# A change to a kernel

A Trainium2 kernel in Tile for eight cores. Each change is traced through the code before it is run; then its result is given, and at the end why.

## The inputs

From the reference program:

~~~python
D_MODEL = 1024
BATCH = 1
SEQ = 256
DEPTH = 2
N_MIXERS = 2
N_CONV_LAYERS = (DEPTH + 1) // 2
N_DELTA_LAYERS = DEPTH // 2
RMS_EPS = 1e-6
LN_EPS = 1e-5
CONV_WIDTH = 31
N_HEADS = 8
HEAD_DIM = D_MODEL // N_HEADS
KEY_DIM = N_HEADS * HEAD_DIM
VAL_DIM = N_HEADS * HEAD_DIM
QKV_DIM = 2 * KEY_DIM + VAL_DIM
N_DIRS = 2
IN_PROJ_DIM = QKV_DIM + VAL_DIM + 2 * N_DIRS * N_HEADS
SHORT_CONV = 5
CHUNK = 64
D_FF = ((8 * D_MODEL // 3 + 127) // 128) * 128
N_EXPERTS = 8
TOP_K = 2
D_FF_EXPERT = 7 * D_MODEL // 2
kernel_name = "hybrid_conformer_gdn_moe_encoder"
~~~

The reference program's inputs, by name, type and shape, before any split over the cores:

~~~text
x: bfloat16 [1, 256, 1024]
mix_norm: bfloat16 [2, 1024]
ffn_norm: bfloat16 [2, 1024]
cf_pw1_w: bfloat16 [1, 1024, 2048]
cf_pw1_b: bfloat16 [1, 2048]
cf_dw_w: bfloat16 [1, 31, 1024]
cf_dw_b: bfloat16 [1, 1024]
cf_ln_g: bfloat16 [1, 1024]
cf_ln_b: bfloat16 [1, 1024]
cf_pw2_w: bfloat16 [1, 1024, 1024]
cf_pw2_b: bfloat16 [1, 1024]
ffn_w_gate: bfloat16 [1, 1024, 2816]
ffn_w_up: bfloat16 [1, 1024, 2816]
ffn_w_down: bfloat16 [1, 2816, 1024]
gdn_w_in: bfloat16 [1, 1024, 4128]
gdn_conv_w: bfloat16 [1, 5, 3072]
gdn_a_log: bfloat16 [1, 2, 8]
gdn_dt_bias: bfloat16 [1, 2, 8]
gdn_o_norm: bfloat16 [1, 128]
gdn_w_out: bfloat16 [1, 1024, 1024]
moe_router: bfloat16 [1, 1024, 8]
moe_w_gate: bfloat16 [1, 8, 1024, 3584]
moe_w_up: bfloat16 [1, 8, 1024, 3584]
moe_w_down: bfloat16 [1, 8, 3584, 1024]
final_norm: bfloat16 [1024]
~~~

## The kernel

This version passes the check below. Parts that the changes do not touch are left out, as marked.

~~~python
import numpy as np
from concourse import mybir
import concourse.bass as bass
BF = mybir.dt.bfloat16
F32 = mybir.dt.float32
FR = mybir.dt.float32r
HF = mybir.dt.float16
AF = mybir.ActivationFunctionType
OP = mybir.AluOpType
AX = mybir.AxisListType
ALL8 = ("core_a", "core_b", "hbm")
G = [list(range(8))]
P = 128
# ... lines 14 to 27 left out
F32C = ("identf",)
FIRST = ("ident", "ones")
def _consts():
    p = np.arange(P)[:, None]
    f = np.arange(P)[None, :]
    mats = {
        "ident": (p == f),
        "ones": np.ones((P, P)),
        "identf": (p == f),
# ... lines 37 to 46 left out
    arr = [np.concatenate([np.asarray(mats[n], np.float32) for n in grp], axis=1)
# ... lines 48 to 57 left out
def kernel(tc, ins, outs):
    nc = tc.nc
    V, S, T, GP, SY = nc.vector, nc.scalar, nc.tensor, nc.gpsimd, nc.sync
# ... lines 61 to 66 left out
    es = ExitStack()
    with es:
        cp = es.enter_context(tc.sbuf_pool(name="cp", bufs=1))
        wl = es.enter_context(tc.sbuf_pool(name="wl", bufs=1))
        ac = es.enter_context(tc.sbuf_pool(name="ac", bufs=1))
        pp_cm = tc.psum_pool(name="pp", bufs=8)
        pp = pp_cm.__enter__()
        psum = {"pool": pp}
        mid_cm = tc.sbuf_pool(name="mid", bufs=1, side="right")
        mid = mid_cm.__enter__()
        early = tc.sbuf_pool(name="early", bufs=1)
        ew = early.__enter__()
        def dep(a, b, sync=True):
            tc.add_manual_dep(a.ins, b.ins.name,
                              mybir.DependencyInfo(mybir.DependencyClass.Sync if sync else mybir.DependencyClass.NoSync,
                                                   mybir.DependencyReason.DATA), reason="order")
        act = {"set": None, "last": None, "anchor": None}
        def table(name):
            if act["set"] == name:
                return
            ld = S.preload_act_table_set(name)
            if act["last"] is not None:
                dep(ld, act["last"], False)
            act.update(set=name, last=ld, anchor=ld)
        LNE, SIL = "natural_log_exp_and_others", "silu_and_others"
        def actf(name, **kw):
            table(name)
            i = S.activation(**kw)
            if act["anchor"] is not None:
                dep(i, act["last"], False)
            act["last"] = i
# ... lines 98 to 100 left out
        def bulk(fn, us):
            bulkq.append((fn, us))
        def issue(us, anchor):
            while bulkq and us > 0:
                fn, t = bulkq.pop(0)
                i = fn()
                if anchor is not None:
                    dep(i, anchor)
                us -= t
        def bank(name, dt=F32):
            return psum["pool"].tile([P, 512 if dt == F32 else 1024], dt, name=name, tag="b")
        wz = cp.tile([P, 512], BF, name="wz")
        V.memset(wz[:], 0.0)
        def keep_warm(n, after):
            ps = bank("warm")
            for _ in range(n):
                dep(T.matmul(ps[:], lhsT=wz[:, 0:P], rhs=wz[:], start=True, stop=True), after, False)
        def allgather(dst, src):
            with tc.collective(replica_groups=G, shared_outs=[dst], sems=1) as cc:
                (r,) = cc.sems
                cc.remote_dma_broadcast_einops(dst, src, remote_sem=r, repeat="R p f -> S p R f")
                cc.wait_inc(r, 16, acquire=[dst])
        def alltoall(dst, src):
            with tc.collective(replica_groups=G, shared_outs=[dst], sems=1) as cc:
                (r,) = cc.sems
                cc.remote_dma_broadcast_einops(dst, src, remote_sem=r, rearrange="R p S f -> S p R f")
                cc.wait_inc(r, 16, acquire=[dst])
        C = {}
        ctile = {}
        grp = ([n for n in names if n in F32C], FIRST, [n for n in names if n not in F32C + FIRST])
        def load_consts(w, eng):
            cst = cp.tile([P, len(grp[w]) * P], F32 if w == 0 else BF, name="cst%d" % w)
            eng.dma_start(out=cst[:], in_=cdram[w][:, :])
            for i, n in enumerate(grp[w]):
                C[n] = cst[:, i * P:(i + 1) * P]
        rows = cp.tile([P, P], BF, name="rows")
        V.memset(rows[:], 0.0)
        rows_a = cp.tile([33, P], BF, name="rows_a")
        rows_m = cp.tile([16, P], BF, name="rows_m")
        rows_n = cp.tile([24, P], BF, name="rows_n")
        def k8(ap):
            return ap.rearrange("l (k p) -> (l k) p", p=P)
        xs = ew.tile([32, 1024], BF, name="xs")
        SY.dma_start(out=xs[:], in_=ins["x"][0])
        load_consts(1, SY)
        SY.dma_start(out=rows_m[:], in_=k8(ins["mix_norm"][:, :]))
        SY.dma_start(out=rows_a[0:31, :], in_=ins["cf_dw_w"][0])
        GP.dma_start(out=rows[64:65, :], in_=ins["cf_dw_b"][:, :])
        GP.dma_start(out=rows[32:40, :], in_=k8(ins["cf_ln_g"][:, :]))
        GP.dma_start(out=rows[40:48, :], in_=k8(ins["cf_ln_b"][:, :]))
        GP.dma_start(out=rows[48:56, :], in_=k8(ins["cf_pw2_b"][:, :]))
        GP.dma_start(out=rows[113:114, :], in_=ins["gdn_o_norm"][:, :])
        pid = nc.partition_id()
# ... lines 154 to 160 stand in the diff
        selp = cp.tile([8, 4], HF, name="selp")
        SY.dma_start(out=selp[:], in_=sdram[:, bass.ds((pid % 2) * 4, 4)])
        iotah = cp.tile([P, 256], HF, name="iotah")
        SY.dma_start(out=iotah[:], in_=idram[:, :])
        rows3 = cp.tile([15, P], BF, name="rows3")
        for j in range(3):
            SY.dma_start(out=rows3[5 * j:5 * j + 5, :],
                         in_=ins["gdn_conv_w"][0][:, bass.ds(pid * P + j * 1024, P)])
        identb, onesb = C["ident"], C["ones"]
        cols = cp.tile([P, P], F32, name="cols")
        nrm = cp.tile([P, 40], F32, name="nrm")
        identh = cp.tile([P, P], HF, name="identh")
        ident256 = cp.tile([P, P], BF, name="ident256")
        onesm = cp.tile([P, P], BF, name="onesm")
        epsb = cp.tile([P, 4], F32, name="epsb")
        for i, v in enumerate((1024.0 * 1e-6, 1e-5, 1e-6, 1.0)):
            V.memset(epsb[:, i:i + 1], v)
        pw2 = ew.tile([P, 8, 1024], BF, name="pw2")
        pw2v = ins["cf_pw2_w"][0].rearrange("(k p) n -> p k n", p=P)
        fg = ew.tile([P, 8, 352], BF, name="fg")
        fu = ew.tile([P, 8, 352], BF, name="fu")
        fd = ew.tile([P, 3, 1024], BF, name="fd")
        FK = (128, 128, 96)
        win = mid.tile([P, 8, 4, P], BF, name="win")
        winv = ins["gdn_w_in"][0].rearrange("(k p) n -> p k n", p=P)
        wg = mid.tile([P, 8, 32], BF, name="wg")
        al = cp.tile([P, 2], BF, name="al")
        dtb = cp.tile([P, 2], BF, name="dtb")
        rt = cp.tile([P, 8, 8], BF, name="rt")
        wout = mid.tile([P, 8, 1024], BF, name="wout")
# ... lines 191 to 196 stand in the diff
            v = ins[n][0].rearrange("(k p) n -> p k n", p=P)
            for k in range(0, 8, 4):
                bulk(dma(t[:, k:k + 4, :], v[:, k:k + 4, :]), 1.1)
        for k in range(3):
            bulk(dma(fd[:FK[k], k, :], ins["ffn_w_down"][0, k * P:k * P + FK[k], :]), 0.75)
        bulk(dma(wg[:], winv[:, :, 4096:4128]), 0.2)
        bulk(dma(al[:], ins["gdn_a_log"][0].rearrange("d h -> (d h)").partition_broadcast(P)), 0.05)
        bulk(dma(dtb[:], ins["gdn_dt_bias"][0].rearrange("d h -> (d h)").partition_broadcast(P)), 0.05)
        bulk(dma(rt[:], ins["moe_router"][0].rearrange("(k p) e -> p k e", p=P)), 0.1)
        for w in (0, 2):
            cst = cp.tile([P, len(grp[w]) * P], F32 if w == 0 else BF, name="cst%d" % w)
            for i, n in enumerate(grp[w]):
                C[n] = cst[:, i * P:(i + 1) * P]
            bulk(dma(cst[:], cdram[w][:, :]), 0.6)
        for j in (1, 0, 2, 3):
            bulk(dma(win[:, :, j, :], winv[:, :, bass.ds(pid * P + j * 1024, P)]), 1.6)
        MW = {}
        def load_moe(pool, e, which, tag=None, into=None):
            name = "m%s%d" % (which, e)
            if which == "d":
                t = into or pool.tile([P, 7, 1024], BF, name=name, tag=tag or name)
                v = ins["moe_w_down"][0, e].rearrange("(k p) n -> p k n", p=P)
                pieces = [(dma(t[:, k:k + 2, :], v[:, k:k + 2, :]), 1.6) for k in (0, 2, 4)] + [(dma(t[:, 6, :], v[:, 6, :]), 0.8)]
            else:
                t = into or pool.tile([P, 8, 896], BF, name=name, tag=tag or name)
                v = ins["moe_w_gate" if which == "g" else "moe_w_up"][0, e].rearrange("(k p) n -> p k n", p=P)
                pieces = [(dma(t[:, k:k + 2, :], v[:, k:k + 2, :]), 1.4) for k in range(0, 8, 2)]
# ... lines 224 to 226 left out
        for k in range(0, 8, 2):
            bulk(dma(wout[:, k:k + 2, :], woutv[:, k:k + 2, :]), 1.6)
# ... lines 229 to 235 left out
        V.tensor_scalar(out=nrm[:, 0:16], in0=nrp[:, 0:16], scalar1=32.0, scalar2=None, op0=OP.mult)
# ... lines 237 to 243 left out
        def rms_stats(xt, tag):
            sq = ac.tile([P, 8, 32], BF, name="sq" + tag, tag="sq")
            S.activation(out=sq[:], in_=xt[:], func=AF.Square)
            ps = bank("st" + tag)
            for k in range(8):
                mm = T.matmul(ps[:, 0:32], lhsT=onesb[:], rhs=sq[:, k, :], start=(k == 0), stop=(k == 7))
            keep_warm(7, mm)
            r = ac.tile([P, 32], F32, name="r" + tag, tag="r")
            V_r(r[:], ps[:, 0:32], 0)
            return r
        last = {}
        def rmsnorm(xt, g0, tag, dt=HF):
            xg = ac.tile([P, 8, 32], F32, name="xg" + tag, tag="xg")
            V.tensor_tensor(out=xg[:], in0=xt[:], in1=nrm[:, g0:g0 + 8].unsqueeze(2).to_broadcast([P, 8, 32]), op=OP.mult)
            if tag == "0":
                V.tensor_copy(cols_a[:], nrp[:, 16:49])
            r = rms_stats(xt, tag)
            h = ac.tile([P, 8, 32], dt, name="h" + tag, tag="h")
            last["h"] = V.tensor_tensor(out=h[:], in0=xg[:], in1=r[:].unsqueeze(1).to_broadcast([P, 8, 32]), op=OP.mult)
            return h
        def gather_h(h, tag):
            ha = ac.tile([P, 8, 256], HF, name="ha" + tag, tag="ha", bufs=2)
            allgather(ha[:], h[:].rearrange("p a b -> p (a b)"))
            return ha[:].rearrange("p r (k t) -> p r k t", k=8)
        def hk(ha, k, t0=0, t1=8):
            return ha[:, t0:t1, k, :]
# ... lines 270 to 276 stand in the diff
        ba = ew.tile([P, 1], F32, name="ba")
        V.tensor_scalar(out=ba[:], in0=cols_a[:, 31:32], scalar1=2.0 ** -7, scalar2=None, op0=OP.mult)
        colp = bank("colp", BF)
        up = ew.tile([P, 256 + 30], HF, name="up")
        V.memset(up[:], 0.0)
        diag = ew.tile([P, 31, P], BF, name="diag")
        for k in range(31):
            if k % 5 < 3:
                dg = V.tensor_scalar(out=diag[:, k, :], in0=identb[:], scalar1=cols_a[:, k:k + 1], scalar2=None, op0=OP.mult)
                dep(dg, last["h"], False)
            else:
                S.activation(out=diag[:, k, :], in_=identb[:], func=AF.Copy, scale=cols_a[:, k:k + 1])
        pa, pbk = bank("pa"), bank("pbk")
        for k in range(8):
            mm = T.matmul(pbk[:, 0:256], lhsT=pw1[:, k, P:256], rhs=hk(ha, k), start=(k == 0), stop=(k == 7))
        for k in range(8):
            mm = T.matmul(pa[:, 0:256], lhsT=pw1[:, k, 0:P], rhs=hk(ha, k), start=(k == 0), stop=(k == 7))
        keep_warm(3, mm)
        table(SIL)
        sg = ew.tile([P, 256], F32, name="sg", tag="sg")
        actf(SIL, out=sg[:], in_=pbk[:, 0:256], func=AF.Tanh, bias=hb[:], scale=0.5)
        ua = ew.tile([P, 256], F32, name="ua", tag="cv")
        V.tensor_scalar(out=ua[:], in0=pa[:, 0:256], scalar1=2.0 ** -7, scalar2=ba[:], op0=OP.mult, op1=OP.add)
        upi = V.scalar_tensor_tensor(out=up[:, 15:271], in0=sg[:], scalar=1.0, in1=ua[:], op0=OP.add, op1=OP.mult)
        dep(T.transpose(colp[:, 0:P], rows[:], identb[:]), mm, False)
        T.transpose(colp[:, P:P + 24], rows_n[:], identb[0:24, 0:24])
        dep(V.tensor_copy(cols[:], colp[:, 0:P]), upi, False)
        V.tensor_scalar(out=nrm[:, 16:40], in0=colp[:, P:P + 24], scalar1=32.0, scalar2=None, op0=OP.mult)
        pc = bank("pc")
        for k in range(31):
            mm = T.matmul(pc[:, 0:256], lhsT=diag[:, k, :], rhs=up[:, k:k + 256], start=(k == 0), stop=(k == 30))
        keep_warm(6, mm)
# ... lines 309 to 313 left out
        issue(8, cvi)
        table(LNE)
        V.tensor_copy(cr[:, :, 0:32], crx[:])
        S.activation(out=cr[:, :, 32:64], in_=crx[:], func=AF.Square)
        pst = bank("pst")
        for k in range(8):
            mm = T.matmul(pst[:, 0:64], lhsT=onesm[:], rhs=cr[:, k, :], start=(k == 0), stop=(k == 7))
        keep_warm(8, mm)
        msq = ew.tile([P, 32], F32, name="msq")
        S.activation(out=msq[:], in_=pst[:, 0:32], func=AF.Square)
        var = ew.tile([P, 32], F32, name="var")
        V.tensor_tensor(out=var[:], in0=pst[:, 32:64], in1=msq[:], op=OP.subtract)
        V.tensor_scalar(out=var[:], in0=var[:], scalar1=0.0, scalar2=None, op0=OP.max)
# ... lines 327 to 334 left out
        V.tensor_tensor(out=ln[:], in0=crx[:], in1=b8(pst[:, 0:32]), op=OP.subtract)
        V.tensor_tensor(out=ln[:], in0=ln[:], in1=bt(cols[:, 32:40]), op=OP.mult)
        V.tensor_tensor(out=ln[:], in0=ln[:], in1=b8(rstd[:]), op=OP.mult)
        V.tensor_tensor(out=ln[:], in0=ln[:], in1=bt(cols[:, 40:48]), op=OP.add)
# ... lines 339 to 342 left out
        V.tensor_tensor(out=xb0[:], in0=x0[:], in1=bt(cols[:, 48:56]), op=OP.add)
        def sq_matmul(w, rhs_of_k, name, base, xn, scale=None):
            ps = bank(name)
            for m in range(8):
                for k in range(8):
                    mm = T.matmul(ps[:, m * 32:(m + 1) * 32], lhsT=w[:, k, m * P:(m + 1) * P], rhs=rhs_of_k(k), start=(k == 0), stop=(k == 7))
            keep_warm(2, mm)
            v = ps[:, 0:256].rearrange("p (m t) -> p m t", m=8)
            if scale is None:
# ... lines 352 to 364 left out
        ha = gather_h(h1, "1")
        issue(10, last["h"])
        hf = ew.tile([P, 3, 256], HF, name="hf")
        for m in range(3):
            M = FK[m]
            pg, pu = bank("pg%d" % m), bank("pu%d" % m)
            for k in range(8):
                mm = T.matmul(pg[:M, 0:256], lhsT=fg[:, k, m * P:m * P + M], rhs=hk(ha, k), start=(k == 0), stop=(k == 7))
            for k in range(8):
                T.matmul(pu[:M, 0:256], lhsT=fu[:, k, m * P:m * P + M], rhs=hk(ha, k), start=(k == 0), stop=(k == 7))
# ... lines 375 to 380 left out
        V.tensor_scalar(out=ident256[:], in0=identb[:], scalar1=256.0, scalar2=None, op0=OP.mult)
        V.tensor_copy(identh[:], identb[:])
        def reduce_send(banks_of, tag, pre, win_us, rcv=None):
            snd = ac.tile([P, 8, 8, 32], HF, name="snd" + tag, tag="ha", bufs=2)
            for d2 in range(4):
                ps = banks_of(d2)
                for j in range(2):
                    d = d2 * 2 + j
                    src = ps[:, j * 256:(j + 1) * 256].rearrange("p (s t) -> p s t", s=8)
                    if j:
                        sn = V.tensor_scalar(out=snd[:, :, d, :], in0=src, scalar1=pre, scalar2=None, op0=OP.mult)
                    else:
                        S.activation(out=snd[:, :, d, :], in_=src, func=AF.Copy, scale=pre)
            rcv = rcv or ac.tile([P, 8, 256], HF, name="rcv" + tag, tag="ha", bufs=2)
            alltoall(rcv[:], snd[:].rearrange("p s a b -> p s (a b)"))
            issue(win_us, sn)
            return rcv
        def reduce_sum(rcv, xprev, tag, xn=None):
            ps = bank("sum" + tag)
            for r in range(8):
                mm = T.matmul(ps[:, 0:256], lhsT=ident256[:], rhs=rcv[:, r, :], start=(r == 0), stop=(r == 7))
            keep_warm(2, mm)
            xn = xn or ac.tile([P, 8, 32], F32, name="xn" + tag, tag="xn", bufs=2)
            V.tensor_tensor(out=xn[:], in0=ps[:, 0:256].rearrange("p (a b) -> p a b", a=8), in1=xprev[:], op=OP.add)
            return xn
        fdn = [bank("fdn%d" % i) for i in range(4)]
        for ks in ((0, 1), (2,)):
            for d in range(8):
                for k in ks:
                    mm = T.matmul(fdn[d // 2][:, (d % 2) * 256:(d % 2 + 1) * 256], lhsT=fd[:FK[k], k, d * P:(d + 1) * P], rhs=hf[:FK[k], k, :],
                             start=(k == 0 and d % 2 == 0), stop=(k == 2), skip_group_check=True)
        keep_warm(9, mm)
        x2 = reduce_sum(reduce_send(lambda d2: fdn[d2], "f", 2.0 ** -2, 3), x1, "f")
        early.__exit__(None, None, None)
        wl2 = es.enter_context(tc.sbuf_pool(name="wl2", bufs=1))
        bulkq += load_moe(wl2, 2, "u")
        gdn_cm = tc.sbuf_pool(name="gdn", bufs=1, side="right")
        gd = gdn_cm.__enter__()
        h2 = rmsnorm(x2, 8, "2")
        ha = gather_h(h2, "2")
        issue(34, last["h"])
# ... lines 422 to 427 left out
        uf, ub = C["uf"], C["ub"]
# ... lines 429 to 431 left out
        V.tensor_copy(wsel[:], wg[:, :, bass.ds(pid, 4, step=8)])
# ... lines 433 to 435 left out
        def proj(w, name, m=P):
            ps = bank(name)
            r = []
            for k in range(8):
                r.append(T.matmul(ps[:m, 0:256], lhsT=w(k), rhs=hk(ha, k), start=(k == 0), stop=(k == 7)))
            return ps, r[0]
        gps4, first_mm = proj(lambda k: wsel[:, k, :], "gps4", 4)
        g4 = gd.tile([4, 256], F32, name="g4")
        S.copy(g4[:], gps4[:4, 0:256])
        gtps = bank("gtps")
        for c in range(2):
            T.transpose(gtps[:, c * 4:(c + 1) * 4], g4[:, c * P:(c + 1) * P], C["identf"][0:4, 0:4])
        kps, _ = proj(lambda k: win[:, k, 1, :], "kps")
# ... lines 449 to 451 left out
        V.tensor_tensor(out=ya[:], in0=gt[:, :, 2:4], in1=dtb[:].unsqueeze(1).to_broadcast([P, 2, 2]), op=OP.add)
        yn = gd.tile([P, 2, 2], F32, name="yn")
        V.scalar_tensor_tensor(out=yn[:], in0=ya[:], scalar=-1.0, in1=ya[:], op0=OP.mult, op1=OP.min)
# ... lines 455 to 459 left out
        V.scalar_tensor_tensor(out=ya[:], in0=ya[:], scalar=0.0, in1=yl[:], op0=OP.max, op1=OP.add)
        la = gd.tile([P, 2, 2], F32, name="la")
        V.scalar_tensor_tensor(out=la[:], in0=ya[:], scalar=-1.0, in1=ea[:].unsqueeze(1).to_broadcast([P, 2, 2]), op0=OP.mult, op1=OP.mult)
# ... lines 463 to 465 left out
        V.tensor_tensor(out=lal[:], in0=la[:], in1=lah[:], op=OP.subtract)
        cc = [gd.tile([P, 256], HF, name="cc%d" % j) for j in range(3)]
        def shortconv(j, ps):
            V.tensor_scalar(out=pd[j][:, 2:258], in0=ps[:, 0:256], scalar1=0.25, scalar2=None, op0=OP.mult)
# ... lines 470 to 472 left out
            th = gd.tile([P, 256], F32, name="th%d" % j, tag="th", bufs=2)
# ... lines 474 to 482 left out
        qps, _ = proj(lambda k: win[:, k, 0, :], "qps")
# ... lines 484 to 489 left out
        V.tensor_scalar(out=nb[:], in0=b4, scalar1=-0.5, scalar2=-0.5, op0=OP.mult, op1=OP.add)
# ... lines 491 to 502 left out
        V.tensor_scalar(out=ngc[:], in0=gc[:, 0:4], scalar1=-1.0, scalar2=None, op0=OP.mult)
        def gtile(name, tag=None, bufs=None):
            return gd.tile([P, 4, P], HF, name=name, tag=tag or name, **({"bufs": bufs} if bufs else {}))
# ... lines 506 to 508 left out
        for n, ms, et in (("a", ("maf", "mab"), e1), ("b", ("mbf", "mbb"), e2)):
            ps = bank("grow" + n)
            for p_, (d, c) in enumerate(POS):
                reg = ps[:, p_ * P:(p_ + 1) * P]
                for i, l in enumerate((lah, lal)):
                    T.matmul(reg, lhsT=l[:, c, d:d + 1].to_broadcast([P, P]), rhs=(uf, ub)[d], start=(i == 0), stop=False)
                T.matmul(reg, lhsT=identh[:], rhs=C[ms[d]], start=False, stop=True)
            if n == "a":
                sumsq(0, 1)
            for p_ in range(4):
                sy = SYS[p_]
                actf(EXT, out=et[:, p_, :], in_=ps[:, p_ * P:(p_ + 1) * P], func=AF.Exp, scale=-1.0 if n == "a" else 1.0,
                     bias=(gc if n == "a" else ngc)[:, sy:sy + 1])
        nbr = bank("nbr")
        for p_ in range(4):
            sy = SYS[p_]
            T.matmul(nbr[:, p_ * P:(p_ + 1) * P], lhsT=nbh[:, sy:sy + 1].to_broadcast([P, P]), rhs=identh[:], start=True, stop=True)
# ... lines 526 to 529 left out
        def l2norm(j, src):
            js = slice(2 * j, 2 * j + 2)
            V.tensor_scalar(out=ssv[:, js], in0=ssp[:, js], scalar1=0.25e-6, scalar2=None, op0=OP.add)
            GP.tensor_tensor(out=rr[:, js], in0=ssv[:, js], in1=mhalf[:, js], op=OP.pow)
            V.tensor_tensor(out=rh[:, js], in0=rr[:, js], in1=qsc[:, js], op=OP.mult)
            rbp = bank("rbp%d" % j)
            for c in range(2):
                T.matmul(rbp[:, c * P:(c + 1) * P], lhsT=rh[:, 2 * j + c:2 * j + c + 1].to_broadcast([P, P]), rhs=identh[:], start=True, stop=True)
# ... lines 538 to 549 left out
        V.tensor_tensor(out=e1d[:], in0=e1n[:], in1=bc4(C["b16x"]), op=OP.mult)
        V.tensor_tensor(out=e2n[:], in0=nbr[:].rearrange("p (s f) -> p s f", s=4), in1=e2[:], op=OP.mult)
        V.tensor_tensor(out=e2d[:], in0=e2n[:], in1=bc4(C["b16x"]), op=OP.mult)
        gkv = gmk[:, 0:256].rearrange("p (c f) -> p c f", c=2)
        id2 = identh[:].unsqueeze(1).to_broadcast([P, 2, P])
        def ht(name, h, w=P, tag="q", bufs=20):
            return gd.tile([P, 2, w], HF, name="%s%d" % (name, h), tag=tag, bufs=bufs)
        def mmh(name, h, eng, *terms, add=None):
            w = terms[0][1].shape[-1]
            ps = bank("p%s%d" % (name, h))
            for j in range(2):
                for i, (a, b) in enumerate(terms):
                    T.matmul(ps[:, j * w:(j + 1) * w], lhsT=identh[:] if a is None else a[:, j, :], rhs=b[:, j, :],
# ... lines 563 to 565 left out
            tf, pf = t[:].rearrange("p a b -> p (a b)"), ps[:, 0:n]
            if add is not None:
                V.tensor_tensor(out=tf, in0=pf, in1=add[:].rearrange("p a b -> p (a b)"), op=OP.add)
            elif eng == 1:
                S.copy(tf, pf)
# ... lines 571 to 576 left out
        for h in range(2):
            hs = slice(2 * h, 2 * h + 2)
            D.append(ht("D", h))
            V.tensor_tensor(out=D[h][:], in0=gkv, in1=e1d[:, hs, :], op=OP.mult)
            DT.append(ht("DT", h))
            V.tensor_tensor(out=DT[h][:], in0=gkv, in1=e2d[:, hs, :], op=OP.mult)
        gks = gd.tile([P, 2, P], HF, name="gks")
        S.copy(gks[:].rearrange("p a b -> p (a b)"), gmk[:, 0:256])
        D2 = both(lambda h: mmh("D2", h, 1, (DT[h], D[h])))
        D2T = both(lambda h: mmh("D2T", h, 0, (D[h], DT[h])))
        for h in range(2):
            TT1.append(ht("TT1", h))
            GP.tensor_tensor(out=TT1[h][:], in0=DT[h][:], in1=id2, op=OP.add)
# ... lines 590 to 594 left out
        vps, _ = proj(lambda k: win[:, k, 2, :], "vps")
        zps, _ = proj(lambda k: win[:, k, 3, :], "zps")
        shortconv(2, vps)
        zth = gd.tile([P, 256], F32, name="zth", tag="th", bufs=2)
# ... lines 599 to 603 left out
        for c in range(2):
            T.transpose(tp[:, c * P:(c + 1) * P], nq[:, c, 0, :], identh[:])
            T.transpose(tp[:, (2 + c) * P:(3 + c) * P], cc[2][:, c * P:(c + 1) * P], identh[:])
        D8 = both(lambda h: mmh("D8", h, 1, (D4T[h], D4[h])))
        TT3 = both(lambda h: mmh("TT3", h, 0, (D4[h], TT2[h]), add=TT2[h]))
        GP.tensor_tensor(out=e1o[:], in0=e1n[:], in1=bc4(C["n16"]), op=OP.mult)
        for h in range(2):
            MO.append(ht("MO", h))
            GP.tensor_tensor(out=MO[h][:], in0=gks[:], in1=e1o[:, 2 * h:2 * h + 2, :], op=OP.mult)
        bv = gd.tile([P, 4], F32, name="bv")
        V.tensor_scalar(out=bv[:], in0=b4, scalar1=1.0, scalar2=None, op0=OP.add)
# ... lines 615 to 617 left out
        V.tensor_tensor(out=glc[:], in0=gc[:, 4:6], in1=gc[:, 0:4:3], op=OP.subtract)
        actf(EXT, out=glc[:], in_=glc[:], func=AF.Exp)
        be = gd.tile([P, 2], F32, name="be")
        V.scalar_tensor_tensor(out=be[:], in0=nb[:, 1:3], scalar=-1.0, in1=ec[:], op0=OP.mult, op1=OP.mult)
        rx = [ht("rx", 0), ht("rx", 1, 256, "x", 3)]
        for p_, (d, c) in enumerate(POS):
            S.activation(out=rx[p_ // 2][:, c, 0:P], in_=tp[:, (2 + c) * P:(3 + c) * P], func=AF.Copy, scale=bv[:, SYS[p_]:SYS[p_] + 1])
        kd = gd.tile([P, 2, P], HF, name="kd")
        ktm = gd.tile([P, 2, P], HF, name="ktm")
        S.copy(ktm[:].rearrange("p a b -> p (a b)"), tp[:, 0:256])
        for c in range(2):
            GP.tensor_scalar(out=rx[1][:, c, P:256], in0=ktm[:, c, :], scalar1=be[:, 1 - c:2 - c], scalar2=None, op0=OP.mult)
        for d in range(2):
            GP.tensor_scalar(out=kd[:, d, :], in0=ktm[:, d, :], scalar1=glc[:, d:d + 1], scalar2=None, op0=OP.mult)
        V.scalar_tensor_tensor(out=zT[:], in0=zth[:], scalar=1.0, in1=zps[:, 0:256], op0=OP.add, op1=OP.mult)
        GP.tensor_scalar(out=zT[:], in0=zT[:], scalar1=cols[:, 113:114], scalar2=2.0 ** -7, op0=OP.mult, op1=OP.mult)
# ... lines 634 to 643 left out
        X = both(lambda h: mmh("X", h, 1 - h, (None, Y2[h]), (Q4T[h], Y2[h])))
# ... lines 645 to 649 left out
        for d in range(2):
            T.matmul(sps[:, d * P:(d + 1) * P], lhsT=kd[:, d, :], rhs=X[0][:, d, :], start=True, stop=True)
        for c in range(2):
            T.transpose(ktp[:, c * P:(c + 1) * P], X[1][:, c, P:256], identh[:])
# ... lines 654 to 656 left out
        S.copy(kcT[:].rearrange("p a b -> p (a b)"), ktp[:, 0:256])
# ... lines 658 to 661 left out
        V.tensor_tensor(out=un[:], in0=X[1][:, :, 0:P], in1=ups[:, 0:256].rearrange("p (c f) -> p c f", c=2), op=OP.subtract)
        pq = bank("pq")
        oq = gd.tile([P, 2, P], F32, name="oq")
        for c in range(2):
            d = 1 - c
            T.matmul(pq[:, c * P:(c + 1) * P], lhsT=nq[:, c, 1, :], rhs=st[:, d, :], start=True, stop=True)
            S.activation(out=oq[:, c, :], in_=pq[:, c * P:(c + 1) * P], func=AF.Copy, scale=ec[:, d:d + 1])
        po = bank("po")
        for c in range(2):
            reg = po[:, c * P:(c + 1) * P]
            T.matmul(reg, lhsT=pt[:, c, :], rhs=X[0][:, c, :], start=True, stop=False)
            T.matmul(reg, lhsT=pt[:, 2 + c, :], rhs=un[:, c, :], start=False, stop=True)
        oo = gd.tile([P, 2, P], F32, name="oo")
        ssq = gd.tile([P, 2], F32, name="ssq")
        junk = gd.tile([P, P], F32, name="junk")
        for c in range(2):
            V.tensor_tensor(out=oo[:, c, :], in0=po[:, c * P:(c + 1) * P], in1=oq[:, c, :], op=OP.add)
            S.activation(out=junk[:], in_=oo[:, c, :], func=AF.Square, accum_out=ssq[:, c:c + 1])
        V_r(ssq[:], ssq[:], 2, scale=1.0 / P)
        ob = gd.tile([P, 2, P], HF, name="ob")
        otp = bank("otp", HF)
        for c in range(2):
            V.tensor_scalar(out=ob[:, c, :], in0=oo[:, c, :], scalar1=ssq[:, c:c + 1], scalar2=None, op0=OP.mult)
            mm = T.transpose(otp[:, c * P:(c + 1) * P], ob[:, c, :], identh[:])
        keep_warm(4, mm)
        os_ = gd.tile([P, 8, 32], HF, name="os_")
        osi = V.tensor_tensor(out=os_[:].rearrange("p a b -> p (a b)"), in0=otp[:, 0:256], in1=zT[:], op=OP.mult)
        dep(V.tensor_copy(rtf[:], rt[:]), osi, False)
        orx = gd.tile([P, 8, 32], HF, name="orx")
        alltoall(orx[:], os_[:])
        issue(4, osi)
        x3 = ac.tile([P, 8, 32], F32, name="x3")
        sq_matmul(wout, lambda k: orx[:, k, :], "wo", x2, x3, 64.0)
        gdn_cm.__exit__(None, None, None)
# ... lines 696 to 701 stand in the diff
        S.activation(out=sq[:], in_=x3[:], func=AF.Square)
        st3 = bank("st3")
        for k in range(8):
            T.matmul(st3[:, 0:32], lhsT=onesb[:], rhs=sq[:, k, :], start=(k == 0), stop=(k == 7))
        r3 = ac.tile([P, 32], F32, name="r3", tag="r")
# ... lines 707 to 721 stand in the diff
        mx = ac.tile([32, 8], F32, name="mx")
        V.max(out=mx[:], in_=lps[:32, 0:8])
        nv1 = ac.tile([32, 1], F32, name="nv1")
        V.scalar_tensor_tensor(out=nv1[:], in0=mx[:, 0:1], scalar=-1.0, in1=rc[:], op0=OP.mult, op1=OP.mult)
        et = ac.tile([32, 2], F32, name="et")
        den = ac.tile([32, 1], F32, name="den")
        actf(LNE, out=et[:], in_=mx[:, 0:2], func=AF.Exp, bias=nv1[:], scale=rc[:], accum_out=den[:])
        eg = ac.tile([32, 8], F32, name="eg")
        actf(LNE, out=eg[:], in_=lps[:32, 0:8], func=AF.Exp, bias=nv1[:], scale=rc[:])
        V.reciprocal(den[:], den[:])
        gate = ac.tile([32, 8], F32, name="gate")
        V.scalar_tensor_tensor(out=gate[:], in0=lps[:32, 0:8], scalar=mx[:, 1:2], in1=eg[:], op0=OP.is_ge, op1=OP.mult)
        V.tensor_scalar(out=gate[:], in0=gate[:], scalar1=den[:], scalar2=None, op0=OP.mult)
        gtp = bank("gtp")
        T.transpose(gtp[:8, 0:32], gate[:], C["identf"][0:32, 0:32])
        gts = ac.tile([8, 32], HF, name="gts")
        gtsi = V.tensor_copy(gts[:], gtp[:8, 0:32])
        ha_t = ac.tile([P, 8, 256], HF, name="ha3", tag="ha", bufs=2)
        gT = late.tile([8, 8, 32], HF, name="gT")
        with tc.collective(replica_groups=G, shared_outs=[ha_t[:], gT[:]], sems=2) as cc:
            c0, c1 = cc.sems
            cc.remote_dma_broadcast_einops(ha_t[:], h3b[:].rearrange("p a b -> p (a b)"), remote_sem=c0, repeat="R p f -> S p R f")
            cc.remote_dma_broadcast_einops(gT[:], gts[:], remote_sem=c1, repeat="R p f -> S p R f")
            cc.wait_inc(c0, 16, acquire=[ha_t[:]])
# ... lines 746 to 771 stand in the diff
        T.matmul(cum[:, 4:8], lhsT=C["uf"], rhs=msk[:, 4:8], start=False, stop=True)
        T.matmul(cum[:, 8:12], lhsT=onesb, rhs=msk[:, 0:4], start=True, stop=False)
# ... lines 774 to 781 stand in the diff
                V.tensor_scalar(out=sm[:, c, :], in0=iotah[:, o * P:(o + 1) * P], scalar1=posc[:, c * 4 + e:c * 4 + e + 1], scalar2=None, op0=OP.is_equal)
            return sm
        def bank_o(o, t, name, dt=F32):
# ... lines 785 to 814 stand in the diff
                                                         skip_runtime_bounds_check_because="clamped to [1, 128] on DVE")
        regs = [T.shape_register(e) for e in range(4)]
        mvs = T.move_shape(regs, [[(1, n)] for n in nv])
        over = nc.values_load(cni[0:1, 4:5], min_val=0, max_val=256,
                              skip_runtime_bounds_check_because="a count of at most 256 tokens, only compared")
        def dyn(e, o, out, lhsT, rhs, **kw):
            if o == 0:
                i = T.matmul(out.shape_from_register(regs[e]), lhsT=lhsT, rhs=rhs.shape_from_register(regs[e]), **kw)
# ... lines 823 to 828 stand in the diff
            for c in range(2):
                col = slice(c * 4 + e, c * 4 + e + 1)
                V.tensor_scalar(out=sg_[:, c, :], in0=iotah[:, o * P:(o + 1) * P], scalar1=posc[:, col], scalar2=gtc[:, col], op0=OP.is_equal, op1=OP.mult)
                T.transpose(ps[:, c * P:(c + 1) * P], sg_[:, c, :], identh[:])
# ... lines 833 to 839 stand in the diff
                nm = min(2, 7 - m0_)
                pg = pgb[it % 2]
                for j, w in enumerate((g, u)):
                    for mm in range(nm):
                        for k in range(8):
                            dyn(e, o, pg[:, (2 * j + mm) * P:(2 * j + mm + 1) * P], w[:, k, (m0_ + mm) * P:(m0_ + mm + 1) * P], xw[:, k, :], start=(k == 0), stop=(k == 7))
                sl = late.tile([P, 256], F32, name="msl%d%d%d" % (e, o, m0_), tag="msl", bufs=2)
# ... lines 847 to 895 stand in the diff
            ys2, scm2 = [None] * 4, [None] * 4
            for e in (3, 1, 2, 0):
                if e == 0:
                    for w in "gud":
# ... lines 900 to 910 stand in the diff
        x4 = reduce_sum(rcvm, x3, "m")
        xgf = ac.tile([P, 8, 32], HF, name="xgf", tag="h")
        V.scalar_tensor_tensor(out=xgf[:], in0=x4[:], scalar=2.0 ** -6, in1=nrm[:, 32:40].unsqueeze(2).to_broadcast([P, 8, 32]), op0=OP.mult, op1=OP.mult)
        sq4 = ac.tile([P, 8, 32], BF, name="sq4", tag="sq")
        S.activation(out=sq4[:], in_=x4[:], func=AF.Square)
        opp = [bank("opp%d" % i, HF) for i in range(2)]
        for k in range(8):
            T.transpose(opp[k // 4][:32, (k % 4) * P:(k % 4 + 1) * P], xgf[:, k, :], identh[:])
        st4 = bank("st4")
        for k in range(8):
            T.matmul(st4[:32, 0:1], lhsT=sq4[:, k, :], rhs=onesb[:, 0:1], start=(k == 0), stop=(k == 7))
        r4 = ac.tile([32, 1], F32, name="r4")
        actf(LNE, out=r4[:], in_=st4[:32, 0:1], func=AF.Ln, bias=epsb[:32, 0:1])
        actf(LNE, out=r4[:], in_=r4[:], func=AF.Exp, scale=-0.5)
        r64 = ac.tile([32, 1], F32, name="r64")
        V.tensor_scalar(out=r64[:], in0=r4[:], scalar1=64.0, scalar2=None, op0=OP.mult)
        of = [ac.tile([32, 512], BF, name="of%d" % i) for i in range(2)]
        V.tensor_scalar(out=of[0][:], in0=opp[0][:32, 0:512], scalar1=r64[:], scalar2=None, op0=OP.mult)
        S.activation(out=of[1][:], in_=opp[1][:32, 0:512], func=AF.Copy, scale=r64[:])
        oa = [late.tile([32, 8, 512], BF, name="oa%d" % i, tag="oa%d" % i) for i in range(2)]
        with tc.collective(replica_groups=G, shared_outs=[oa[0][:], oa[1][:]], sems=2) as cc:
            for i in range(2):
                cc.remote_dma_broadcast_einops(oa[i][:], of[i][:], remote_sem=cc.sems[i], repeat="R p f -> S p R f")
            for i in range(2):
                cc.wait_inc(cc.sems[i], 16, acquire=[oa[i][:]])
        for i in range(2):
            SY.dma_start(out=out[0, :, i * 512:(i + 1) * 512].rearrange("(r t) d -> t r d", r=8), in_=oa[i][:])
~~~

## The check

Each version is built for the chip and then run in the instruction-level simulator with its race detector on. The run must end, and the outputs must be finite and agree with the reference within bounds. A version can fail by a data race, a semaphore race, a deadlock, NaN or inf, wrong values, a read of memory that it has not written, or a refusal by the build. The simulator fills memory that was never written with NaN and refuses most reads of bytes that still belong to an earlier tile. Tile gives a tile its slot at its first write; tiles of one tag take their slots in the order in which the code first writes them, while other ready work may be reordered; a deadlock over slots is found when the kernel is built.

## Change 1, to the kernel above

~~~diff
--- before.py
+++ after.py
@@ -154,7 +154,6 @@
         pw1 = ew.tile([P, 8, 256], BF, name="pw1")
         pw1v = ins["cf_pw1_w"][0].rearrange("(k p) n -> p k n", p=P)
         SY.dma_start(out=pw1[:, :, P:256], in_=pw1v[:, :, bass.ds(pid * P + 1024, P)])
-        SY.dma_start(out=pw1[:, :, 0:P], in_=pw1v[:, :, bass.ds(pid * P, P)])
         S.dma_start(out=rows_a[31:33, :], in_=ins["cf_pw1_b"][0].rearrange("(j c) -> j c", j=2)[:, bass.ds(pid * P, P)])
         SY.dma_start(out=rows_n[0:16, :], in_=k8(ins["ffn_norm"][:, :]))
         SY.dma_start(out=rows_n[16:24, :], in_=ins["final_norm"][:].rearrange("(k p) -> k p", p=P))
@@ -191,6 +190,7 @@
         woutv = ins["gdn_w_out"][0].rearrange("(k p) n -> p k n", p=P)
         def dma(out, in_):
             return lambda: SY.dma_start(out=out, in_=in_)
+        bulk(dma(pw1[:, :, 0:P], pw1v[:, :, bass.ds(pid * P, P)]), 1.5)
         for k in range(8):
             bulk(dma(pw2[:, k, :], pw2v[:, k, :]), 0.8)
         for (t, n) in ((fg, "ffn_w_gate"), (fu, "ffn_w_up")):
@@ -270,7 +270,7 @@
         h0 = rmsnorm(x0, 0, "0")
         table(SIL)
         ha = gather_h(h0, "0")
-        issue(9.5, last["h"])
+        issue(11, last["h"])
         V.tensor_scalar(out=onesm[:], in0=onesb[:], scalar1=2.0 ** -10, scalar2=None, op0=OP.mult)
         hb = ew.tile([P, 1], F32, name="hb")
         V.tensor_scalar(out=hb[:], in0=cols_a[:, 32:33], scalar1=0.5, scalar2=None, op0=OP.mult)
@@ -696,6 +696,11 @@
         mid_cm.__exit__(None, None, None)
         late = es.enter_context(tc.sbuf_pool(name="late", bufs=1))
         bulkq += load_moe(late, 2, "d")
+        pp_cm.__exit__(None, None, None)
+        pm = es.enter_context(tc.psum_pool(name="pm", bufs=1))
+        psum["pool"] = es.enter_context(tc.psum_pool(name="pb", bufs=4))
+        pgb = [pm.tile([P, 512], F32, name="pgb%d" % i) for i in range(2)]
+        ydb = [pm.tile([P, 512], F32, name="ydb%d" % i) for i in range(2)]
         xg = ac.tile([P, 8, 32], F32, name="xg3", tag="xg")
         V.tensor_tensor(out=xg[:], in0=x3[:], in1=nrm[:, 24:32].unsqueeze(2).to_broadcast([P, 8, 32]), op=OP.mult)
         sq = ac.tile([P, 8, 32], BF, name="sq3", tag="sq")
@@ -707,15 +712,14 @@
         V_r(r3[:], st3[:, 0:32], 0)
         h3b = ac.tile([P, 8, 32], HF, name="h3b")
         h3i = V.tensor_tensor(out=h3b[:], in0=xg[:], in1=r3[:].unsqueeze(1).to_broadcast([P, 8, 32]), op=OP.mult)
-        zz = late.tile([P, 512], BF, name="zz")
-        GP.memset(zz[:], 0.0)
         lps = bank("lps")
         for k in range(8):
             T.matmul(lps[:32, 0:8], lhsT=xg[:, k, :], rhs=rtf[:, k, :], start=(k == 0), stop=(k == 7))
         st3c = bank("st3c")
         for k in range(8):
             mm = T.matmul(st3c[:32, 0:1], lhsT=sq[:, k, :], rhs=onesb[:, 0:1], start=(k == 0), stop=(k == 7))
-        keep_warm(5, mm)
+        for t in pgb + ydb:
+            dep(T.matmul(t[:], lhsT=wz[:, 0:P], rhs=wz[:], start=True, stop=True), mm, False)
         rc = ac.tile([32, 1], F32, name="rc")
         actf(LNE, out=rc[:], in_=st3c[:32, 0:1], func=AF.Ln, bias=epsb[:32, 0:1])
         actf(LNE, out=rc[:], in_=rc[:], func=AF.Exp, scale=-0.5)
@@ -746,26 +750,32 @@
             cc.wait_inc(c1, 16, acquire=[gT[:]])
         ha = ha_t[:].rearrange("p r (k t) -> p r k t", k=8)
         issue(100, gtsi)
-        pp_cm.__exit__(None, None, None)
-        pm = es.enter_context(tc.psum_pool(name="pm", bufs=1))
-        psum["pool"] = es.enter_context(tc.psum_pool(name="pb", bufs=4))
-        pgb = [pm.tile([P, 512], F32, name="pgb%d" % i) for i in range(2)]
-        ydb = [pm.tile([P, 512], F32, name="ydb%d" % i) for i in range(2)]
-        for t in pgb + ydb:
-            T.matmul(t[:], lhsT=zz[:, 0:P], rhs=zz[:], start=True, stop=True)
+        def keep_warm_pg(n, after):
+            for _ in range(n):
+                dep(T.matmul(ydb[0][:], lhsT=wz[:, 0:P], rhs=wz[:], start=True, stop=True), after, False)
         hT = late.tile([P, 2, 1024], HF, name="hT")
+        gtk = bank("gtk")
+        halves = [bank("tps%d" % i, HF)[:, 0:512] for i in range(2)]
+        msk = late.tile([P, 8], BF, name="msk")
         for c in range(2):
-            tps = bank("tps%d" % c, HF)
             for k in range(8):
                 for r in range(4):
-                    T.transpose(tps[r * 32:(r + 1) * 32, k * P:(k + 1) * P], ha[:, c * 4 + r, k, :], identh[:], tile_position=(0, r * 32))
-            V.tensor_copy(hT[:, c, 0:512], tps[:, 0:512])
-            S.copy(hT[:, c, 512:1024], tps[:, 512:1024])
-        gtk = bank("gtk")
-        for c in range(2):
-            T.matmul(gtk[:, c * 4:(c + 1) * 4], lhsT=gT[:, c * 4:(c + 1) * 4, :].rearrange("p a b -> p (a b)"), rhs=selp[:], start=True, stop=True)
-        msk = late.tile([P, 8], BF, name="msk")
-        V.tensor_scalar(out=msk[:], in0=gtk[:, 0:8], scalar1=0.0, scalar2=None, op0=OP.is_gt)
+                    i = T.transpose(halves[2 * c + k // 4][r * 32:(r + 1) * 32, (k % 4) * P:(k % 4 + 1) * P], ha[:, c * 4 + r, k, :], identh[:], tile_position=(0, r * 32))
+                    if c == 1 and k == 0:
+                        dep(i, gi, False)
+            if c == 0:
+                for c_ in range(2):
+                    gi = T.matmul(gtk[:, c_ * 4:(c_ + 1) * 4], lhsT=gT[:, c_ * 4:(c_ + 1) * 4, :].rearrange("p a b -> p (a b)"), rhs=selp[:], start=True, stop=True)
+                    dep(gi, i, False)
+                cp0 = V.tensor_copy(hT[:, c, 0:512], halves[0])
+                S.copy(hT[:, c, 512:1024], halves[1])
+                dep(V.tensor_scalar(out=msk[:], in0=gtk[:, 0:8], scalar1=0.0, scalar2=None, op0=OP.is_gt), cp0, False)
+                gtc = late.tile([P, 8], F32, name="gtc")
+                V.tensor_copy(gtc[:], gtk[:, 0:8])
+                halves += [bank("tps%d" % i, HF)[:, 0:512] for i in range(2, 4)]
+            else:
+                V.tensor_copy(hT[:, c, 0:512], halves[2])
+                S.copy(hT[:, c, 512:1024], halves[3])
         cum = bank("cum")
         T.matmul(cum[:, 0:4], lhsT=C["uf"], rhs=msk[:, 0:4], start=True, stop=True)
         T.matmul(cum[:, 4:8], lhsT=onesb, rhs=msk[:, 0:4], start=True, stop=False)
@@ -774,8 +784,6 @@
         T.matmul(cum[:, 8:12], lhsT=onesb, rhs=msk[:, 4:8], start=False, stop=True)
         posc = late.tile([P, 8], F32, name="posc")
         V.tensor_tensor(out=posc[:], in0=cum[:, 0:8], in1=msk[:], op=OP.mult)
-        gtc = late.tile([P, 8], F32, name="gtc")
-        S.copy(gtc[:], gtk[:, 0:8])
         def slots(e, o):
             sm = late.tile([P, 2, P], BF, name="sm%d%d" % (e, o), tag="sm%d" % e)
             for c in range(2):
@@ -785,30 +793,14 @@
             if o == 0:
                 return bank(name, dt)
             return t[:] if dt == F32 else t[:].bitcast(dt)
-        def gather_x(e, o, sm):
-            xw = late.tile([P, 8, P], BF, name="xw%d%d" % (e, o), tag="xw", bufs=2)
-            for hb_ in range(2):
-                ps = bank_o(o, ydb[hb_], "gx%d%d%d" % (e, o, hb_))
-                for kk in range(4):
-                    k = hb_ * 4 + kk
-                    for c in range(2):
-                        T.matmul(ps[:, kk * P:(kk + 1) * P], lhsT=hT[:, c, k * P:(k + 1) * P], rhs=sm[:, c, :], start=(c == 0), stop=(c == 1))
-                dst = xw[:, hb_ * 4:hb_ * 4 + 4, :].rearrange("p a b -> p (a b)")
-                if hb_:
-                    S.copy(dst, ps[:])
-                else:
-                    V.tensor_copy(dst, ps[:])
-            return xw
-        sms = [slots(e, 0) for e in range(2)]
-        xws = [gather_x(e, 0, sms[e]) for e in range(2)]
         cn8 = late.tile([8, 1], F32, name="cn8")
         mk8 = late.tile([8, 256], HF, name="mk8")
         V.tensor_scalar(out=mk8[:], in0=gT[:].rearrange("p a b -> p (a b)"), scalar1=0.0, scalar2=None, op0=OP.is_gt)
         V.tensor_reduce(out=cn8[:], in_=mk8[:], op=OP.add, axis=AX.X)
-        T.transpose(gtk[0:1, 16:24], cn8[:], C["identf"][0:8, 0:8])
+        T.transpose(cum[0:1, 16:24], cn8[:], C["identf"][0:8, 0:8])
         cnf = late.tile([1, 5], F32, name="cnf")
         V.tensor_scalar(out=cnf[:, 0:4], in0=cum[0:1, 8:12], scalar1=1.0, scalar2=128.0, op0=OP.max, op1=OP.min)
-        V.tensor_reduce(out=cnf[:, 4:5], in_=gtk[0:1, 16:24], op=OP.max, axis=AX.X)
+        V.tensor_reduce(out=cnf[:, 4:5], in_=cum[0:1, 16:24], op=OP.max, axis=AX.X)
         cni = late.tile([1, 5], mybir.dt.int32, name="cni")
         V.tensor_copy(cni[:], cnf[:])
         _, nv = nc.values_load_multi_w_load_instructions(cni[0:1, 0:4], engines=[mybir.EngineType.PE], min_val=1, max_val=128,
@@ -823,6 +815,22 @@
                 dep(i, mvs, False)
             else:
                 T.matmul(out, lhsT=lhsT, rhs=rhs, **kw)
+        def plain(e, o, out, lhsT, rhs, **kw):
+            T.matmul(out, lhsT=lhsT, rhs=rhs, **kw)
+        def gather_x(e, o, sm):
+            xw = late.tile([P, 8, P], BF, name="xw%d%d" % (e, o), tag="xw", bufs=3)
+            for hb_ in range(2):
+                ps = ydb[hb_][:] if o or e > 1 else bank("gx%d%d" % (e, hb_))[:]
+                for kk in range(4):
+                    k = hb_ * 4 + kk
+                    for c in range(2):
+                        (dyn if e > 1 else plain)(e, o, ps[:, kk * P:(kk + 1) * P], hT[:, c, k * P:(k + 1) * P], sm[:, c, :], start=(c == 0), stop=(c == 1))
+                dst = xw[:, hb_ * 4:hb_ * 4 + 4, :].rearrange("p a b -> p (a b)")
+                if hb_:
+                    S.copy(dst, ps)
+                else:
+                    V.tensor_copy(dst, ps)
+            return xw
         def scatter_mat(e, o):
             sg_ = late.tile([P, 2, P], HF, name="sg%d%d" % (e, o), tag="sg", bufs=2)
             ps = bank_o(o, pgb[1], "sct%d%d" % (e, o), HF)
@@ -833,7 +841,7 @@
             m = late.tile([P, 256], HF, name="sc%d%d" % (e, o), tag="sc%d" % e)
             S.copy(m[:], ps[:, 0:256])
             return m
-        def expert_up(e, o, xw):
+        def expert_up(e, o, xw, mid_fn=None):
             g, u = MW[(e, 'g')], MW[(e, 'u')]
             hm = late.tile([P, 7, P], BF, name="hm%d%d" % (e, o), tag="hm", bufs=2)
             for it, m0_ in enumerate(range(0, 7, 2)):
@@ -847,49 +855,71 @@
                 actf(SIL, out=sl[:, 0:nm * P], in_=pg[:, 0:nm * P], func=AF.Silu)
                 V.scalar_tensor_tensor(out=hm[:, m0_:m0_ + nm, :].rearrange("p a b -> p (a b)"), in0=sl[:, 0:nm * P], scalar=2.0 ** -6,
                                        in1=pg[:, 256:256 + nm * P], op0=OP.mult, op1=OP.mult)
+                if it == 0 and mid_fn is not None:
+                    mid_fn()
             return hm
         def expert_down(e, o, hm):
             dn = MW[(e, 'd')]
             yT = late.tile([P, 8, P], HF, name="yT%d%d" % (e, o), tag="yT")
             for q in range(2):
-                for d4 in range(4):
-                    d = q * 4 + d4
-                    for m in range(7):
-                        dyn(e, o, ydb[q][:, d4 * P:(d4 + 1) * P], dn[:, m, d * P:(d + 1) * P], hm[:, m, :], start=(m == 0), stop=(m == 6))
+                for ms in ((range(6), range(6, 7)) if q == 0 else (range(7),)):
+                    for d4 in range(4):
+                        d = q * 4 + d4
+                        for m in ms:
+                            dyn(e, o, ydb[q][:, d4 * P:(d4 + 1) * P], dn[:, m, d * P:(d + 1) * P], hm[:, m, :],
+                                start=(m == 0 and (q == 1 or d4 == 0)), stop=(m == 6), skip_group_check=True)
                 dst = yT[:, q * 4:q * 4 + 4, :].rearrange("p a b -> p (a b)")
                 if q:
                     S.activation(out=dst, in_=ydb[q][:], func=AF.Copy, scale=0.25)
                 else:
                     V.tensor_scalar(out=dst, in0=ydb[q][:], scalar1=0.25, scalar2=None, op0=OP.mult)
+            return yT
+        def slot_major(e, o, yT):
             y = late.tile([P, 1024], HF, name="y%d%d" % (e, o), tag="y%d" % e)
-            ps = bank_o(o, pgb[0], "yp%d%d" % (e, o), HF)
+            if o == 0 and e < 3:
+                ps = [bank("yp%d%d" % (e, i), HF)[:, 0:512] for i in range(2)]
+            elif o == 0:
+                ps = [t[:].bitcast(HF)[:, 0:512] for t in pgb]
+            else:
+                ps = [pgb[0][:].bitcast(HF)[:, i * 512:(i + 1) * 512] for i in range(2)]
             for d in range(8):
-                T.transpose(ps[:, d * P:(d + 1) * P], yT[:, d, :], identh[:])
-            V.tensor_copy(y[:, 0:512], ps[:, 0:512])
-            S.copy(y[:, 512:1024], ps[:, 512:1024])
+                T.transpose(ps[d // 4][:, (d % 4) * P:(d % 4 + 1) * P], yT[:, d, :], identh[:])
+            V.tensor_copy(y[:, 0:512], ps[0])
+            S.copy(y[:, 512:1024], ps[1])
             return y
-        ys, scm = [], []
+        sms = [slots(e, 0) for e in range(2)]
+        xws = [gather_x(e, 0, sms[e]) for e in range(2)]
+        ys, scm, yTs = [], [], {}
         for e in range(4):
-            hm = expert_up(e, 0, xws[e])
-            if e + 2 < 4:
-                sms.append(slots(e + 2, 0))
-                xws.append(gather_x(e + 2, 0, sms[e + 2]))
-            ys.append(expert_down(e, 0, hm))
-            scm.append(scatter_mat(e, 0))
+            def between():
+                if e:
+                    ys.append(slot_major(e - 1, 0, yTs[e - 1]))
+                if e + 2 < 4:
+                    sms.append(slots(e + 2, 0))
+                    xws.append(gather_x(e + 2, 0, sms[e + 2]))
+            hm = expert_up(e, 0, xws[e], between)
+            if e >= 2:
+                for e_ in ((0, 1, 2) if e == 2 else (3,)):
+                    scm.append(scatter_mat(e_, 0))
+            yTs[e] = expert_down(e, 0, hm)
             if e == 0:
                 for w in "gud":
                     bulkq += load_moe(wl, 3, w, tag="m%s0" % w)
                 issue(100, None)
         table(LNE)
         moeps = [bank("mo%d" % i) for i in range(4)]
-        def combine(ys, scm, first):
-            for d in range(8):
-                for e in range(4):
+        def combine(ys, scm, ds, es, first=True):
+            for d in ds:
+                for e in es:
                     i = T.matmul(moeps[d // 2][:, (d % 2) * 256:(d % 2 + 1) * 256], lhsT=ys[e][:, d * P:(d + 1) * P], rhs=scm[e][:],
-                             start=(first and e == 0 and d % 2 == 0), stop=(e == 3), skip_group_check=True)
+                             start=(e == 0 and d % 2 == 0), stop=(e == 3), skip_group_check=True)
             return i
-        mmc = combine(ys, scm, True)
-        keep_warm(10, mmc)
+        combine(ys, scm, range(0, 5), range(3))
+        ys.append(slot_major(3, 0, yTs[3]))
+        combine(ys, scm, range(5, 6), range(3))
+        combine(ys, scm, range(0, 6), (3,))
+        mmc = combine(ys, scm, range(6, 8), range(4))
+        keep_warm_pg(8, mmc)
         rcvm = reduce_send(lambda d2: moeps[d2], "m", 1.0, 0)
         keep = dict(act)
         with tc.If(over > P):
@@ -900,11 +930,11 @@
                         for fn, _ in load_moe(wl, 0, w, into=MW[(3, w)]):
                             fn()
                 hm = expert_up(e, 1, gather_x(e, 1, slots(e, 1)))
-                ys2[e] = expert_down(e, 1, hm)
+                ys2[e] = slot_major(e, 1, expert_down(e, 1, hm))
                 scm2[e] = scatter_mat(e, 1)
             table(LNE)
             moeps = [bank("mp%d" % i) for i in range(4)]
-            combine(ys2, scm2, True)
+            combine(ys2, scm2, range(8), range(4))
             rcv2 = late.tile([P, 8, 256], HF, name="rcv2")
             reduce_sum(reduce_send(lambda d2: moeps[d2], "o", 1.0, 0, rcv2), x3, "o", x3)
         act.update(keep)
~~~

### Trace

1. Hunks in order.
 - H1/H2: the load of `pw1[:, :, 0:P]` leaves the direct SY list and becomes the first entry of `bulkq`, cost 1.5.
 - H3: `issue(9.5, ...)` becomes `issue(11, ...)`.
 - H4: the PSUM pool swap (`pp` of 8 banks to `pm` with `pgb`, `ydb`, plus `pb` of 4) moves ahead of `st3`.
 - H5: `zz` goes; the four bank-filling matmuls use `wz` and replace `keep_warm(5, mm)`.
 - H6: `keep_warm_pg` on `ydb[0]`; hT transposes go through four half-used banks; `gtk`, `msk`, `gtc` move between c=0 and c=1.
 - H8/H9: `gather_x` moves below `dyn`, the count transpose goes to `cum[0:1, 16:24]`, and tag `xw` has 3 bufs.
 - H10/H11: `expert_up` gets `mid_fn`; `expert_down` reorders q=0 and returns yT; `slot_major` is split out; scatter matrices 0 and 1 are built later; `combine` takes ranges.
 - H12: the overflow branch uses the new functions.

2. Is `pw1[:, :, 0:P]` written before `pa` reads it? `issue(11, last["h"])` pops the pw1 entry first, leaving 9.5. The rest then behaves as before: 8 × 0.8 = 6.4 leaves 3.1, and three 1.1 pieces follow. The `pa` matmuls stand later in the text, so Tile records DMA to matmul as a read after write. `pbk` reads columns P:256, still loaded directly. The anchor `last["h"]` is set in `rmsnorm`, which does not read pw1, so no cycle forms. Closed.

3. Pool swap. 4 + 4 = 8 banks replace 8. Tiles `st3`, `lps`, `st3c`, `gtp` are the first four of `pb` and fill s0..s3. `keep_warm(5)` would have taken another slot, but it is gone. The old `wo` bank is read by `sq_matmul` when producing x3, earlier in the text, so new tiles wait on its release. Nothing in `pp` is used afterwards, since `bank` looks up `psum["pool"]` at call time.

4. Who initialises `pgb` and `ydb`? `dep(T.matmul(t[:], lhsT=wz[:, 0:P], rhs=wz[:], start=True, stop=True), mm, False)` writes 128 partitions by 512 columns of zeros. `wz` is in `cp`, is memset at the start and is never freed. The printed lines show no other reader of `zz`.

5. The hT block. Order of first writes: tps0 (k 0..3), tps1 (k 4..7), gtk, tps2, tps3, cum. `gtk` is named first, but a slot comes at first write. tps0, tps1, gtk and tps2 take four slots; tps3 needs one of them released, for which the V copy of tps0 is enough, and cum a second, for which the S copy of tps1 is enough. Do those copies wait on anything later? `cp0` waits only on the c=0 transposes. Order edges: gi after the last c=0 transpose, c=1 k=0 transposes after gi, msk after cp0. None points backwards. `halves[2 * c + k // 4]` for c=1 gives 2 and 3, appended in the c=0 branch. Columns run (k % 4)*128 up to 512. Copies cover hT 0:512 and 512:1024 for both c.

6. `gtk` after the move: its last readers are msk and gtc. The count transpose now targets cum, whose groups in 0:12 are all stopped. The Trainium skill (PSUM page) says a first_mm clears only bits, so `cum[0:1, 8:12]` keeps its data for `cnf`. The transpose writes 16:24, which the reduce reads. V and PE on that bank are ordered by bank tracking. `cum` is released after cnf, posc and the reduce, all before the gx tiles in the text. Clean.

7. `gather_x` with `dyn` for e=2, 3. regs and mvs are created above it. For e=2 it is called after the first pair of expert_up(0): ydb holds zeros, n2 columns of each 128 block are written, and the copy reads all 512, all initialised. For e=3, called in expert_up(1), columns past n3 may hold expert 0's outputs. Does anything consume them? `dyn` reads `xw` through `shape_from_register`, so only n3 columns. In the overflow branch o=1 sends `dyn` to the full matmul. The stale data stays unused there.

8. Stale columns reaching yT: ydb past n can hold gathered h or another expert's outputs, finite values of a size already cast to fp16. slot_major turns them into rows past the count. `scatter_mat` has `is_equal` against posc times the gate, so those rows are zero. Finite times zero adds nothing. No transpose bits in fp16 reach a later `dyn`: `pgb` gets them only for e=3 and for o=1, whose following matmuls write full blocks.

9. expert_down, q=0. First trip d4=0, m=0: start=True clears the bank's bits on all quadrants. d4=0 m=1..5 add. d4=1, m=0 has start=False with clear bits, so it overwrites; m=1..5 add. Middle: d4=2 alike. Then m=6 for d4=0..3 adds on set bits over the same n columns. No start falls in between, so no open partial sum is lost. For q=1 each d4 runs m=0..6 with its own start, one after another, and finished blocks keep their data. `skip_group_check=True` reaches `T.matmul` through kw.

10. Slot rotation. `xw`: xw0, xw1, xw2 take three slots; expert_up(0) still reads xw0 when xw2 is written mid-way, so two bufs would cycle, three do not. xw3 takes xw0's slot during expert_up(1), after all reads of xw0. `yT` has one buf: yT0 is read by slot_major(0) in expert_up(1), before expert_down(1) writes yT1. Likewise yT1 in expert_up(2) and yT2 in expert_up(3); yT3 is the last of this loop. `hm` has two bufs; hm(e) is finished by expert_down(e). Weights of expert 0 are released before expert 3 loads, as the loads follow expert_down(0).

11. pb slots in the expert loop: gx00, gx01, gx10, gx11, yp00, yp01, yp10, yp11, three sct, yp20, yp21, sct3. Each is copied out right after filling. e=3's slot_major uses pgb after expert_up(3) has read it. Then mo0..mo3 hold all four slots, and a fifth bank before the sends would cycle. The only calls between are slot_major(3) on pgb and `keep_warm_pg` on ydb[0]. The ydb[0] value was read into yT3 first.

12. `combine`. First call: d=0..4, e=0..2: start at d=0, 2, 4; d=1, 3 overwrite cleared halves. Then d=5, e=0..2: the half-bank 256:512 of mo2 was cleared at d=4's start and not written since, so e=0 overwrites. Then e=3 for d=0..5 adds, start False. Last d=6, 7 with e=0..3: start at d=6. Every block gets four terms. ys has 3 entries at the first call and 4 by the e=3 call; scm has 0, 1, 2 from e=2 and 3 from e=3. Overflow: lists filled for 3, 1, 2, 0, then range(8), range(4).

13. Closures: `between` uses the loop's e and is called in the same trip at it == 0. e=0: gather 2. e=1: slot_major 0, gather 3. e=2: slot_major 1. e=3: slot_major 2. xws[e] exists each time.

14. Space: `xw` adds 128·8·2 = 2048 B and `zz` gives back 1024 B per partition. Growth is 1 KiB; the total cannot be formed.

15. Operands: GpSimd gains no PSUM access; V and S copies take one PSUM input. bf16 and fp16 go to PSUM only by transposes with even, aligned runs. In `slot_major` with o=1, V and S read one bank's halves; bank tracking serialises them.

16. Weighing: no fault was found. The riskiest new access is the split accumulation in ydb[0], closed by `start=(m == 0 and (q == 1 or d4 == 0))`. Next is the four-bank budget around `moeps`, closed by `keep_warm_pg` and the pgb branch of `slot_major`. What remains is the unformed SBUF total and the left-out lines. The forecast is a pass.

Verdict before the run: it passes the check (chance of passing: 86 in 100).

### Result

The version passed the check.

## Why change 1 passed

A near version read memory that it had not written, or went out of bounds:

~~~text
concourse.bass_interp.WorkerFailure: Worker process crashed during simulation: 1 (exit code 1), 2 (exit code 1), 3 (exit code 1), 4 (exit code 1), 5 (exit code 1), 6 (exit code 1), 7 (exit code 1), 8 (exit code 1)
Worker 1 raised RuntimeError: Attempt to read data for psum tensor gx200_1706 (id: 109) accessed memory that's potentially conflicting with
- gx000_1535 (line 111, id: 105)
(The other workers' errors are in this exception's `raised`, and on stderr.)
~~~

From that version to this one (the hunks that bear on the fault; 5 others are left out):

~~~diff
--- before.py
+++ after.py
@@ -818,7 +819,7 @@
             T.matmul(out, lhsT=lhsT, rhs=rhs, **kw)
         def gather_x(e, o, sm):
-            xw = late.tile([P, 8, P], BF, name="xw%d%d" % (e, o), tag="xw", bufs=2)
+            xw = late.tile([P, 8, P], BF, name="xw%d%d" % (e, o), tag="xw", bufs=3)
             for hb_ in range(2):
-                ps = bank_o(o, ydb[hb_], "gx%d%d%d" % (e, o, hb_))
+                ps = ydb[hb_][:] if o or e > 1 else bank("gx%d%d" % (e, hb_))[:]
                 for kk in range(4):
                     k = hb_ * 4 + kk
@@ -827,7 +828,7 @@
                 dst = xw[:, hb_ * 4:hb_ * 4 + 4, :].rearrange("p a b -> p (a b)")
                 if hb_:
-                    S.copy(dst, ps[:])
+                    S.copy(dst, ps)
                 else:
-                    V.tensor_copy(dst, ps[:])
+                    V.tensor_copy(dst, ps)
             return xw
         def scatter_mat(e, o):
~~~

`dyn` writes only the run-time count of columns in each 128-column block, while the evacuation in `gather_x` copies all 512 fp32 columns of the bank. The rest must already belong to the same tile.

Here `ps = ydb[hb_][:] if o or e > 1 else bank("gx%d%d" % (e, hb_))[:]` ensures that. Experts 2 and 3, the only ones gathered through `dyn` at `o == 0`, use `ydb`. Those are single tiles of pool `pm`, never rotated, and the loop `for t in pgb + ydb:` writes each in full from `wz`. Experts 0 and 1 take rotating banks, but `plain` fills them completely. Leftovers copied into `xw` are dropped, because `rhs.shape_from_register(regs[e])` reads only the counted columns.

The near version used `bank_o(o, ydb[hb_], ...)`, which at `o == 0` returns a fresh `bank` for every expert. Its message names `gx200` (expert 2, half 0) reading bytes still belonging to `gx000` (expert 0, half 0): the same slot, only partly rewritten by `dyn`. The reading instruction is likely the `V.tensor_copy` of half 0, since the message names only tiles.

The deciding rule, that a read such as this copy's may not touch an earlier tile's bytes, is the checker's and shows in the message. By the printed code the near version's leftovers too would have been dropped later; its effect on a chip is not run.

The trace in hindsight. The forecast was right. Step 7 decided it: gathers 2 and 3 write part of `ydb`, the copy reads all 512 columns, and step 4's matmuls had written them. Steps 7 and 8 also show why the leftovers are harmless. Two side claims of the trace are too strong, though neither changes the verdict. Step 11 says that a fifth bank before the sends would cycle. That does not hold for a warm-up bank after the last `combine`: the kernel before the change passed with `keep_warm(10, mmc)` taking a fifth tile of the four-slot pool there, which only waits for the sends' copies. Step 10 says that two `xw` bufs would cycle, but no remaining work of `expert_up(0)` depends on `xw2`, so by the stated slot rule the copy into it would only wait for `xw0` to be released. Step 16 ranked the split accumulation first, though the partial gather was what broke the near version. The pass settles on the simulator the doubts about the unformed SBUF total, the three `xw` slots and the four banks around `moeps`. The pass does not show whether the `over > P` arm ran.

To carry over. When a matmul's width comes from a register but the copy out of PSUM is full width, check that its tile has already been written in full, and is not a fresh tile in a rotating slot that only such matmuls have written.
